# A change to a kernel

A Trainium2 kernel in raw Bass. Each change is traced through the code before it is run; then its result is given, and at the end why.

## The inputs

From the reference program:

~~~python
D_MODEL = 1024
BATCH = 1
SEQ = 1024
DEPTH = 2
DEC_BATCH = 8
DEC_SEQ = 4
PAST_LEN = 8192
PAGE_SIZE = 128
N_EVEN = (DEPTH + 1) // 2
N_ODD = DEPTH // 2
MLA_HEADS = 8
MLA_NOPE = 64
MLA_ROPE = 32
MLA_V = 64
MLA_Q_LORA = 384
MLA_KV_LORA = 256
MLA_WIDTH = MLA_HEADS * MLA_V
MLA_SCALE = (MLA_NOPE + MLA_ROPE) ** -0.5
ROPE_THETA = 10000.0
S5_GROUPS = 32
S5_GROUP_CH = 16
S5_STATE = 64
S5_WIDTH = S5_GROUPS * S5_GROUP_CH
NSA_HEADS = 16
NSA_KV_GROUPS = 2
NSA_REP = NSA_HEADS // NSA_KV_GROUPS
NSA_HEAD_DIM = 64
NSA_WIDTH = NSA_HEADS * NSA_HEAD_DIM
NSA_KV_WIDTH = NSA_KV_GROUPS * NSA_HEAD_DIM
NSA_BLOCK = 64
NSA_TOPK = 16
NSA_WINDOW = 512
NSA_QCHUNK = 64
NSA_SCALE = NSA_HEAD_DIM ** -0.5
FORCED_BONUS = float(NSA_REP + 1)
Q_BLOCK = 128
EPS = 1e-6
EVEN_SIZES = (MLA_Q_LORA, MLA_KV_LORA, MLA_ROPE, MLA_WIDTH, S5_WIDTH, S5_WIDTH)
EVEN_IN = sum(EVEN_SIZES)
ODD_SIZES = (NSA_WIDTH,) + (NSA_KV_WIDTH,) * 6 + (3 * NSA_HEADS, NSA_WIDTH)
ODD_IN = sum(ODD_SIZES)
~~~

The reference program's inputs, by name, type and shape:

~~~text
x_prompt: float32 [1, 1024, 1024]
x_sample: float32 [8, 4, 1024]
cache_mla: float32 [1, 640, 128, 288]
state_s5: float32 [1, 8, 32, 64, 2]
cache_nsa_kv: float32 [1, 640, 128, 4, 2, 64]
state_nsa_win: float32 [1, 8, 512, 2, 2, 64]
page_table: int32 [8, 64]
norm_even: float32 [1, 1024]
w_in_even: float32 [1, 1024, 2208]
mla_g_q: float32 [1, 384]
mla_g_kv: float32 [1, 256]
mla_w_uq: float32 [1, 384, 8, 96]
mla_w_uk: float32 [1, 256, 8, 64]
mla_w_uv: float32 [1, 256, 8, 64]
s5_lambda_re: float32 [1, 32, 64]
s5_lambda_im: float32 [1, 32, 64]
s5_log_dt: float32 [1, 32]
s5_b_re: float32 [1, 32, 64, 16]
s5_b_im: float32 [1, 32, 64, 16]
s5_c_re: float32 [1, 32, 16, 64]
s5_c_im: float32 [1, 32, 16, 64]
s5_d: float32 [1, 32, 16]
s5_w_glu: float32 [1, 512, 512]
s5_b_glu: float32 [1, 512]
w_out_even: float32 [1, 1024, 1024]
norm_odd: float32 [1, 1024]
w_in_odd: float32 [1, 1024, 2864]
nsa_pe_k: float32 [1, 64, 64]
nsa_pe_v: float32 [1, 64, 64]
nsa_phi1_k: float32 [1, 4096, 64]
nsa_phi2_k: float32 [1, 64, 64]
nsa_phi1_v: float32 [1, 4096, 64]
nsa_phi2_v: float32 [1, 64, 64]
w_out_odd: float32 [1, 1024, 1024]
norm_final: float32 [1024]
~~~

## The kernel

This version passes the check below. Parts that the changes do not touch are left out, as marked.

~~~python
from contextlib import ExitStack
import numpy as np
import concourse.bass as bass
import concourse.mybir as mybir
F32 = mybir.dt.float32
I32 = mybir.dt.int32
ALU = mybir.AluOpType
ACT = mybir.ActivationFunctionType
AX = mybir.AxisListType.X
ds = bass.ds
P = 128
D_MODEL, SEQ, DB, DT = 1024, 1024, 8, 4
NS = DB * DT
NTOK = SEQ + NS
NTILE = SEQ // P
KD = D_MODEL // P
PAST, PAGE = 8192, 128
NPAGE = PAST // PAGE
# ... lines 19 to 21 left out
MH, NOPE, ROPE, MV = 8, 64, 32, 64
# ... lines 23 to 29 left out
SG, SC, SN = 32, 16, 64
CH = 8
NCH = SEQ // CH
NPAIR = SG // 2
NH, NG, HD = 16, 2, 64
NR = NH // NG
HQ = HD + 32
NW = NH * HD
KVW = NG * HD
# ... lines 39 to 62 left out
        block = ctx.enter_context(nc.Block())
        @block.sync
        def _(sp):
            sp.dma_start(c["ident"][:], a["c_ident"]).then_inc(s_load, 16)
            sp.dma_start(c["causal"][:], a["c_causal"]).then_inc(s_load, 16)
            sp.dma_start(c["winlow"][:], a["c_winlow"]).then_inc(s_load, 16)
            sp.dma_start(c["pages"][:], a["page_table"].rearrange("b p -> (b p)").unsqueeze(0)).then_inc(s_load, 16)
            sp.wait_ge(s_load, 64)
def even_projection(nc, a, d, c, act_t):
    zaT, zbT, cqT, ckvT, krT = (act_t[k] for k in ("zaT", "zbT", "cqT", "ckvT", "krT"))
    with ExitStack() as ctx:
        ctx.callback(nc.all_engine_barrier)
        def sb(name, shape):
            return ctx.enter_context(nc.sbuf_tensor(name, shape, F32))
# ... lines 77 to 92 left out
        S = {n: cleared(nc, ctx, "ev_s_" + n) for n in names}
        bank = c["bank"]
        with nc.Block() as block:
            @block.sync
            def _(sp):
                for k in range(KD):
                    sp.dma_start(w[:, k, :], a["w_in_even"][0, k * P:(k + 1) * P, :]).then_inc(s_w, 16)
                sp.dma_start(g[:], a["norm_even"][0].rearrange("(k p) -> p k", p=P), allow_slow_non_contiguous=True).then_inc(s_w, 16)
                sp.dma_start(gq[:], a["mla_g_q"][0].rearrange("(k p) -> p k", p=P), allow_slow_non_contiguous=True).then_inc(s_w, 16)
                sp.dma_start(gkv[:], a["mla_g_kv"][0].partition_broadcast(P)).then_inc(s_w, 16)
                sp.wait_ge(s_w, 16 * (KD + 3))
        def tile(n, tok0, prompt, i):
            with nc.Block() as block:
                @block.sync
                def _(sp):
# ... lines 108 to 111 left out
                    dst = a["o_mla_rows_prompt"][0, 0, ds(tok0, n), :] if prompt else a["o_mla_rows_sample"][0].rearrange("b t r -> (b t) r")
                    sp.dma_start(dst, rows[:n]).then_inc(S["out"], 16)
                    sp.wait_ge(S["u"], 4)
                    for e in range(4):
                        if prompt:
                            dst = d["u"][ds(P * e, P), :, ds(i * (P // CH), P // CH)]
                            sp.dma_start(dst, uS[:, e, :].rearrange("p (j k) -> p j k", j=CH)).then_inc(S["out"], 16)
# ... lines 119 to 136 left out
                def _(pe):
                    pe.wait_ge(S["rs"], 2)
                    for k in range(KD):
                        t = nc.tensor.transpose(bank[:, k // 4, (k % 4) * n:(k % 4 + 1) * n], h[:n, k * P:(k + 1) * P], c["ident"][:n, :n])
# ... lines 141 to 154 left out
                        t = nc.tensor.transpose(bank[:, 7, k * n:(k + 1) * n], cqn[:n, k * P:(k + 1) * P], c["ident"][:n, :n])
                    pe.wait_ge(S["rows"], 1)
                    for k in range(2):
                        t = nc.tensor.transpose(bank[:, 0, k * n:(k + 1) * n], rows[:n, k * P:(k + 1) * P], c["ident"][:n, :n])
                    t = nc.tensor.transpose(bank[:QD, 0, 2 * n:3 * n], rows[:n, ROW - QD:ROW], c["ident"][:n, :n])
# ... lines 160 to 205 left out
        with nc.Fori(0, NTILE) as i:
            tile(P, i * P, True, i)
            next_iteration(nc, S.values())
        tile(NS, SEQ, False, None)
def attention(nc, c, block, S, buf, units, qT, kdim):
# ... lines 211 to 216 stand in the diff
        return bank[:, 2 * (u % 2):2 * (u % 2) + 2, :].rearrange("p a b -> p (a b)")
    pT_ps = bank[:, 4:6, :].rearrange("p a b -> p (a b)")
    def o_ps(u):
        return bank[:, 6, (u % 2) * HD:(u % 2 + 1) * HD]
    @block.tensor
# ... lines 222 to 228 stand in the diff
            for lo in range(0, w, 512):
                hi = min(w, lo + 512)
                t = nc.tensor.matmul(scores_ps(u)[:, lo:hi], qT[:kdim, unit["q0"]:unit["q0"] + P], unit["kT"][:, lo:hi], start=True, stop=True)
            t.then_inc(S["sc"], 1)
        def values(u):
# ... lines 234 to 237 left out
            for b in range(unit["nblk"]):
                t = nc.tensor.transpose(pT_ps[:, b * P:(b + 1) * P], p[:, u % 2, b * P:(b + 1) * P], c["ident"][:])
            t.then_inc(S["tr"], 1)
        def weighted(u):
# ... lines 242 to 244 left out
                pe.wait_ge(S["o"], u - 1)
            for lo in range(0, P, HD):
                for b in range(unit["nblk"]):
                    t = nc.tensor.matmul(o_ps(u)[lo:lo + HD], pT[:, u % 2, b * P + lo:b * P + lo + HD], unit["v"](b), start=b == 0, stop=b == unit["nblk"] - 1)
            t.then_inc(S["pv"], 1)
# ... lines 250 to 255 stand in the diff
            if u >= 1:
                weighted(u - 1)
# ... lines 258 to 265 stand in the diff
                act.wait_ge(S["tr"], u - 1)
# ... lines 267 to 272 stand in the diff
        def maximum(u):
            dve.wait_ge(S["sc"], u + 1)
            for lo, m in units[u]["masks"]:
                link(nc.vector.tensor_tensor(scores_ps(u)[:, lo:lo + P], scores_ps(u)[:, lo:lo + P], m, ALU.add))
            nc.vector.tensor_reduce(nmax[:, u % 2:u % 2 + 1], scores_ps(u)[:, :width(u)], AX, ALU.max, negate=True).then_inc(S["mx"], 1)
        def turned(u):
# ... lines 279 to 282 left out
                dve.wait_ge(S["pv"], u - 1)
            nc.vector.tensor_copy(pT[:, u % 2, :width(u)], pT_ps[:, :width(u)]).then_inc(S["pT"], 1)
        def out(u):
            dve.wait_ge(S["pv"], u + 1)
            dve.wait_ge(S["rd"], u + 1)
            units[u]["finish"](o_ps(u), rden[:, u % 2:u % 2 + 1], link).then_inc(S["o"], 1)
# ... lines 289 to 294 stand in the diff
                out(u - 1)
            turned(u)
        out(n - 1)
        dve.wait_ge(S["o"], n)
ATT_SEMS = ["qk", "sc", "mx", "exp", "tr", "rd", "pT", "pv", "o", "dv"]
def mla_prompt(nc, a, d, c, act_t):
    cqT, ckvT, krT, oa, qlat, qrope = (act_t[k] for k in ("cqT", "ckvT", "krT", "oa", "qlat", "qrope"))
    bank = c["bank"]
    with ExitStack() as ctx:
        ctx.callback(nc.all_engine_barrier)
        def sb(name, shape):
            return ctx.enter_context(nc.sbuf_tensor(name, shape, F32))
# ... lines 307 to 315 left out
        buf = {"p": sb("mp_p", [P, 2, SEQ]), "pT": sb("mp_pT", [P, 2, SEQ]), "nmax": sb("mp_nmax", [P, 2]),
               "den": sb("mp_den", [P, 2]), "rden": sb("mp_rden", [P, 2])}
        S = {n: cleared(nc, ctx, "mp_s_" + n) for n in ["tab", "w", "pre", "ev"] + ATT_SEMS}
        half = ROPE // 2
        with nc.Block() as block:
            @block.sync
            def _(sp):
                sp.dma_start(cosT[NOPE:QD], a["c_rope_cosT"]).then_inc(S["tab"], 16)
                sp.dma_start(sinT[NOPE:QD], a["c_rope_sinT"]).then_inc(S["tab"], 16)
                sp.wait_ge(S["tab"], 32)
        with nc.Fori(0, MH) as h:
            with nc.Block() as block:
                @block.sync
                def _(sp):
                    uq = a["mla_w_uq"][0].rearrange("(k p) h e -> p k h e", p=P)
                    sp.dma_start(wq[:, :, 0:QD], uq[:, :, ds(h, 1), :].rearrange("p k h e -> p k (h e)")).then_inc(S["w"], 16)
                    for lo, src in ((QD, NOPE + half), (QD + half, NOPE)):
                        sp.dma_start(wq[:, :, lo:lo + half], uq[:, :, ds(h, 1), src:src + half].rearrange("p k h e -> p k (h e)")).then_inc(S["w"], 16)
                    for dst, src in ((wk, a["mla_w_uk"]), (wv, a["mla_w_uv"])):
                        sp.dma_start(dst[:], src[0].rearrange("(k p) h e -> p k h e", p=P)[:, :, ds(h, 1), :].rearrange("p k h e -> p k (h e)")).then_inc(S["w"], 16)
                parts = ((0, 512), (512, 512), (SEQ, NS))
                def pe_before(pe):
# ... lines 338 to 348 left out
                        t = nc.tensor.transpose(bank[:NOPE, 7, k * P:(k + 1) * P], wk[:, k, :], c["ident"][:])
# ... lines 350 to 359 left out
                def dve_before(dve, link):
# ... lines 361 to 372 left out
                    for j in range(2):
                        dve.wait_ge(S["pre"], 5 + j)
                        nc.vector.tensor_copy(krT[:NOPE, j * 512:(j + 1) * 512], bank[:NOPE, 2 * j, :]).then_inc(S["qk"], 1)
                    dve.wait_ge(S["pre"], 7)
                    link(nc.vector.tensor_copy(qlat[:, :, ds(h, 1), :].rearrange("p k h t -> p k (h t)"), bank[:, 4, 0:2 * NS].rearrange("p (k t) -> p k t", k=2)))
                    nc.vector.tensor_copy(qrope[NOPE:QD, ds(h, 1), :].rearrange("p h t -> p (h t)"), qT[NOPE:QD, SEQ:NTOK]).then_inc(S["qk"], 1)
                def finish(i):
                    def f(o, r, link):
                        return nc.vector.tensor_scalar(oa[:, i, ds(h * MV, MV)], o, r, None, ALU.mult)
# ... lines 382 to 384 left out
                buf.update(pe_before=pe_before, dve_before=dve_before, qk_ready=3)
                attention(nc, c, block, S, buf, units, qT, QD)
            next_iteration(nc, [s for n, s in S.items() if n != "tab"])
def mla_sample(nc, a, d, c, act_t):
    ckvT, krT, oa, qlat, qrope = (act_t[k] for k in ("ckvT", "krT", "oa", "qlat", "qrope"))
    bank = c["bank"]
    NQ = MH * DT
    GP = 4
    NG4 = NPAGE // GP
    with ExitStack() as ctx:
        ctx.callback(nc.all_engine_barrier)
        def sb(name, shape):
            return ctx.enter_context(nc.sbuf_tensor(name, shape, F32))
# ... lines 398 to 417 left out
        names = ["new", "q", "tr", "kT", "kR", "sc", "s", "mx", "exp", "pt", "pT", "pv", "ol", "olt", "dv", "done"]
        S = {n: cleared(nc, ctx, "ms_s_" + n) for n in names}
        s_group = [cleared(nc, ctx, f"ms_s_group{i}") for i in range(NG4)]
        def load_group(eng, b, gi):
            pages = [eng.value_load(c["pages"][0:1, ds(b * NPAGE + GP * gi + j, 1)], min_val=0, max_val=POOL - 1) for j in range(GP)]
            for j, page in enumerate(pages):
                eng.dma_start(pg[:, GP * gi + j, :], a["cache_mla"][0, ds(page, 1)].rearrange("a p r -> (a p) r")).then_inc(s_group[gi], 16)
        def load_next(eng, b, queue):
            nxt = eng.snap((b + 1) % DB)
            for gi in range(queue, NG4, 2):
                eng.wait_ge(S["pv"], gi + 1)
                eng.sem_clear(s_group[gi])
                load_group(eng, nxt, gi)
        with nc.Block() as block:
            @block.sync
# ... lines 433 to 440 stand in the diff
                nc.vector.memset(knew[:NOPE], 0.0).then_inc(S["done"], 1)
                dve.wait_ge(S["done"], 2)
        with nc.Fori(0, DB) as b:
            with nc.Block() as block:
                @block.sync
                def _(sp):
                    sp.dma_start(new[:], a["o_mla_rows_sample"][0, ds(b, 1)].rearrange("b t r -> (b t) r")).then_inc(S["new"], 16)
                    load_next(sp, b, 0)
                @block.scalar
                def _(act):
                    for gi in range(NG4):
                        act.wait_ge(S["tr"], gi + 1)
                        if gi >= 2:
                            act.wait_ge(S["sc"], gi - 1)
                        nc.scalar.activation(rT[:QD, gi % 2, :], bank[:QD, 3 * (gi % 2) + 2, :], ACT.Copy).then_inc(S["kR"], 1)
                        if gi >= 1:
                            act.wait_ge(S["sc"], gi)
                            nc.scalar.activation(s[:, (gi - 1) * 512:gi * 512], bank[:NQ, 6 + (gi - 1) % 2, :], ACT.Copy).then_inc(S["s"], 1)
                    act.wait_ge(S["sc"], NG4)
# ... lines 460 to 462 left out
                    nc.scalar.activation(sn[:], sn[:], ACT.Exp, bias=nmax[:], accum_out=gden[:, NG4:NG4 + 1]).then_inc(S["exp"], 1)
                    for gi in range(NG4):
                        nc.scalar.activation(s[:, gi * 512:(gi + 1) * 512], s[:, gi * 512:(gi + 1) * 512], ACT.Exp, bias=nmax[:],
# ... lines 466 to 468 left out
                def _(pe):
                    def turn(gi):
# ... lines 471 to 474 left out
                        for j in range(GP):
                            for k in range(2):
                                nc.tensor.transpose(bank[:, 3 * (gi % 2) + k, j * P:(j + 1) * P], pg[:, GP * gi + j, k * P:(k + 1) * P], c["ident"][:])
                            t = nc.tensor.transpose(bank[:QD, 3 * (gi % 2) + 2, j * P:(j + 1) * P], pg[:, GP * gi + j, ROW - QD:ROW], c["ident"][:])
                        t.then_inc(S["tr"], 1)
                    def score(gi):
# ... lines 481 to 487 left out
                        nc.tensor.matmul(o, qr[:QD, :], rT[:QD, gi % 2, :], start=False, stop=True).then_inc(S["sc"], 1)
# ... lines 489 to 498 left out
                    nc.tensor.matmul(o, qr[:QD, :], knew[:QD, :], start=False, stop=True).then_inc(S["sc"], 1)
# ... lines 500 to 504 left out
                            t = nc.tensor.transpose(bank[:, 1 + gi % 2, j * NQ:(j + 1) * NQ], s[:, (GP * gi + j) * P:(GP * gi + j + 1) * P], c["ident"][:NQ, :NQ])
                        t.then_inc(S["pt"], 1)
                    pe.wait_ge(S["exp"], 1)
                    nc.tensor.transpose(bank[:DT, 3, 0:NQ], sn[:], c["ident"][:NQ, :NQ]).then_inc(S["pt"], 1)
# ... lines 509 to 522 left out
                        t = nc.tensor.transpose(bank[:, 5, k * NQ:(k + 1) * NQ], ol[:, k * P:(k + 1) * P], c["ident"][:NQ, :NQ])
                    t.then_inc(S["olt"], 1)
                @block.vector
                def _(dve):
# ... lines 527 to 531 left out
                    for gi in range(NG4):
                        dve.wait_ge(S["tr"], gi + 1)
                        if gi >= 2:
                            dve.wait_ge(S["sc"], gi - 1)
# ... lines 536 to 542 left out
                    dve.wait_ge(S["sc"], NG4 + 1)
# ... lines 544 to 567 left out
            def _(sp):
                for gi in range(NG4):
                    sp.wait_ge(s_group[gi], 16 * GP)
                for k in range(2):
                    sp.dma_start(wv[k], a["mla_w_uv"][0, k * P:(k + 1) * P].rearrange("p h e -> p (h e)")).then_inc(s_w, 16)
            @block.tensor
            def _(pe):
                pe.wait_ge(s_w, 48)
                for h in range(MH):
                    for k in range(2):
                        t = nc.tensor.matmul(bank[:NS, 0, h * MV:(h + 1) * MV], olT[:, k, h].rearrange("p b t -> p (b t)"), wv[k][:, h * MV:(h + 1) * MV],
                                             start=k == 0, stop=k == 1)
                t.then_inc(S["pv"], 1)
            @block.vector
            def _(dve):
                dve.wait_ge(S["pv"], 1)
                nc.vector.tensor_copy(oa[:NS, NTILE, :], bank[:NS, 0, :]).then_inc(S["ol"], 1)
                dve.wait_ge(S["ol"], 1)
def s5_matrices(nc, a, d, c, m):
    bank = c["bank"]
    with ExitStack() as ctx:
        ctx.callback(nc.all_engine_barrier)
        def sb(name, shape):
            return ctx.enter_context(nc.sbuf_tensor(name, shape, F32))
# ... lines 592 to 621 left out
        with nc.Block() as block:
# ... lines 623 to 642 left out
            def _(pool):
                nc.gpsimd.memset(toep[:], 0.0).then_inc(s_zero, 1)
            @block.scalar
            def _(act):
                act.wait_ge(s_ld, 16 * NLOAD)
                nc.scalar.activation(w[:, 0], ldt[:], ACT.Exp).then_inc(s_act, 1)
                act.wait_ge(s_arg, 1)
                nc.scalar.activation(w[:, 2], w[:, 1], ACT.Exp).then_inc(s_act, 1)
                act.wait_ge(s_arg, 2)
                nc.scalar.activation(m["rot"][:, 1], w[:, 4], ACT.Sin).then_inc(s_act, 1)
                nc.scalar.activation(w[:, 5], w[:, 4], ACT.Sin, scale=0.5).then_inc(s_act, 1)
# ... lines 654 to 658 left out
                        t = nc.tensor.transpose(bank[:, 0, (2 * i + hf) * P:(2 * i + hf + 1) * P], c_in[:, i, hf, :], c["ident"][:])
# ... lines 660 to 663 left out
                        t = nc.tensor.transpose(bank[:, 4 * i + k // 4, (k % 4) * P:(k % 4 + 1) * P], xb[:, i, k].rearrange("p j q -> p (j q)"), c["ident"][:])
# ... lines 665 to 677 left out
            def _(dve):
# ... lines 679 to 734 left out
                cx = [cT[:, i].unsqueeze(2).broadcast_to((P, NPAIR, CH + 1, SC)) for i in range(2)]
# ... lines 736 to 754 left out
def s5_prompt(nc, a, d, c, m, hlast):
    bank = c["bank"]
# ... lines 757 to 759 left out
    with ExitStack() as ctx:
        ctx.callback(nc.all_engine_barrier)
        def sb(name, shape):
            return ctx.enter_context(nc.sbuf_tensor(name, shape, F32))
# ... lines 764 to 773 left out
        S = {n: cleared(nc, ctx, "sp_s_" + n) for n in names}
# ... lines 775 to 810 left out
                def _(act):
                    for q4 in range(4):
                        act.wait_ge(S["y"], q4 + 1)
                        nc.scalar.activation(y[:, 4 * q4:4 * q4 + 4, :].rearrange("p g k -> p (g k)"), bank[:, 4 + q4, :], ACT.Gelu_apprx_tanh).then_inc(S["g"], 1)
# ... lines 815 to 859 left out
def s5_sample(nc, a, d, c, m, hlast):
    bank = c["bank"]
    out, binT, toep = m["out"], m["binT"], m["toep"]
    LO = P - DT * SC
    with ExitStack() as ctx:
        ctx.callback(nc.all_engine_barrier)
        def sb(name, shape):
            return ctx.enter_context(nc.sbuf_tensor(name, shape, F32))
# ... lines 868 to 876 left out
        S = {n: cleared(nc, ctx, "ss_s_" + n) for n in names}
# ... lines 878 to 894 left out
                    x = nc.tensor.transpose(bank[:, 0, i * P:(i + 1) * P], st_in[:, :, i], c["ident"][:])
# ... lines 896 to 909 left out
                    nc.tensor.transpose(bank[:, 4, i * P:(i + 1) * P], hl[:, i].rearrange("p b k -> p (b k)"), c["ident"][:])
                    x = nc.tensor.transpose(bank[:NPAIR, 5, i * P:(i + 1) * P], hlast[:, i, :], c["ident"][:])
                x.then_inc(S["stt"], 1)
            @block.scalar
            def _(act):
                act.wait_ge(S["y"], 1)
                for r in range(2):
                    nc.scalar.activation(y[LO:P].rearrange("p (k r) b -> p r k b", r=2)[:, r], bank[LO:P, 6 + r, 0:NPAIR * DB].rearrange("p (k b) -> p k b", b=DB),
                                         ACT.Gelu_apprx_tanh).then_inc(S["g"], 1)
# ... lines 919 to 938 left out
def even_output(nc, a, d, c, act_t):
    zaT, zbT, oa = act_t["zaT"], act_t["zbT"], act_t["oa"]
    bank = c["bank"]
    with ExitStack() as ctx:
        ctx.callback(nc.all_engine_barrier)
        def sb(name, shape):
            return ctx.enter_context(nc.sbuf_tensor(name, shape, F32))
# ... lines 946 to 957 left out
        S = {n: cleared(nc, ctx, "eo_s_" + n) for n in names}
        with nc.Block() as block:
            @block.sync
            def _(sp):
                sp.dma_start(wg[:], a["s5_w_glu"][0].rearrange("(k p) n -> p k n", p=P)).then_inc(s_wg, 16)
                sp.dma_start(bg[:], a["s5_b_glu"][0].rearrange("(k p) -> p k", p=P), allow_slow_non_contiguous=True).then_inc(s_wg, 16)
                for k in range(KD):
                    sp.dma_start(wo[:, k], a["w_out_even"][0, k * P:(k + 1) * P, :]).then_inc(s_wo, 16)
# ... lines 966 to 968 left out
                def _(sp):
                    sp.wait_ge(s_wg, 32)
                    if j < 2:
                        for i in range(CH):
                            src = d["y"].rearrange("(e p) i k -> p e i k", p=P)[:, :, i, j * 64:(j + 1) * 64]
                            sp.dma_start(gT[:, :, i * 64:(i + 1) * 64], src).then_inc(S["g"], 16)
                    else:
                        sp.dma_start(gT[:, :, 0:NS], d["ys"].rearrange("(e p) t b -> p e (t b)", p=P)).then_inc(S["g"], 16)
                @block.tensor
                def _(pe):
                    pe.wait_ge(S["g"], 16 * (CH if j < 2 else 1))
                    pe.wait_ge(s_wg, 32)
                    for e in range(4):
                        for k in range(4):
                            t = nc.tensor.matmul(bank[:, e, :n], wg[:, k, e * P:(e + 1) * P], gT[:, k, :n], start=k == 0, stop=k == 3)
                        t.then_inc(S["mm"], 1)
                @block.scalar
                def _(act):
                    for e in range(4):
                        act.wait_ge(S["mm"], e + 1)
                        if e >= 2:
                            act.wait_ge(S["dv"], 2 * (e - 1))
                        nc.scalar.activation(sg[:, e % 2, :n], bank[:, e, :n], ACT.Sigmoid, bias=bg[:, e:e + 1]).then_inc(S["sg"], 1)
# ... lines 992 to 1007 left out
                def _(sp):
                    src = a["x_prompt"][0, ds(tok0, n), :] if prompt else a["x_sample"].rearrange("b t d -> (b t) d")
                    sp.dma_start(x[:n], src).then_inc(S["x"], 16)
                    sp.wait_ge(S["x1"], 2)
                    sp.dma_start(d["x1"][ds(tok0, n), :], x1[:n]).then_inc(S["st"], 16)
                    sp.wait_ge(S["st"], 16)
# ... lines 1014 to 1018 left out
                        t = nc.tensor.transpose(bank[:, 0, k * n:(k + 1) * n], sg[:n, 0, k * P:(k + 1) * P], c["ident"][:n, :n])
# ... lines 1020 to 1027 left out
                def _(act):
                    nc.scalar.activation(sg[:n, 0, :], oa[:n, ds(i, 1), :].rearrange("p i e -> p (i e)"), ACT.Copy).then_inc(S["T"], 1)
                    nc.scalar.activation(mixb[:, :, :n], zbT[:, :, ds(tok0, n)], ACT.Copy).then_inc(S["mix"], 1)
                @block.vector
                def _(dve):
                    dve.wait_ge(S["T"], 2)
                    nc.vector.tensor_tensor(mixa[:, :, :n], bank[:, 0, :4 * n].rearrange("p (k t) -> p k t", k=4), zaT[:, :, ds(tok0, n)], ALU.mult).then_inc(S["mix"], 1)
                    dve.wait_ge(S["x"], 16)
                    for hf in range(2):
                        dve.wait_ge(S["o"], hf + 1)
                        cols = slice(hf * 512, (hf + 1) * 512)
                        nc.vector.tensor_tensor(x1[:n, cols], bank[:n, 1 + hf, :], x[:n, cols], ALU.add).then_inc(S["x1"], 1)
# ... lines 1040 to 1043 left out
def odd_projection(nc, a, d, c, o):
    kv, ksT, kwT, gate, kTs = (o[k] for k in ("kv", "ksT", "kwT", "gate", "kTs"))
    bank = c["bank"]
    chunks = ((0, 512), (512, 6 * KVW + 3 * NH), (6 * KVW + 3 * NH, 6 * KVW + 3 * NH + 512), (6 * KVW + 3 * NH + 512, ODD_TOK))
    with ExitStack() as ctx:
        ctx.callback(nc.all_engine_barrier)
        def sb(name, shape):
            return ctx.enter_context(nc.sbuf_tensor(name, shape, F32))
# ... lines 1052 to 1062 left out
        S = {n: cleared(nc, ctx, "op_s_" + n) for n in names}
# ... lines 1064 to 1067 left out
            def _(dve):
                for dst in (ksT, kwT):
                    nc.vector.memset(dst[HD:HQ], 0.0).then_inc(s_zero, 1)
# ... lines 1071 to 1080 left out
        def tile(n, tok0, i, prompt):
            with nc.Block() as block:
# ... lines 1083 to 1101 left out
                def _(pool):
                    if prompt:
                        pool.wait_ge(S["tk"], 2)
                        nc.gpsimd.tensor_copy(kv[:, ds(i, 1), :].rearrange("p i c -> p (i c)"), tk[:]).then_inc(S["kv"], 1)
# ... lines 1106 to 1118 left out
                def _(pe):
                    pe.wait_ge(S["rs"], 2)
                    for k in range(KD):
                        t = nc.tensor.transpose(bank[:, k // 4, (k % 4) * n:(k % 4 + 1) * n], h[:n, k * P:(k + 1) * P], c["ident"][:n, :n])
# ... lines 1123 to 1134 left out
                    if prompt:
                        for j in range(4):
                            lo = (2 * KVW if j < 2 else 4 * KVW) + (j % 2) * HD
                            t = nc.tensor.transpose(bank[:HD, 0, j * n:(j + 1) * n], tk[:n, lo:lo + HD], c["ident"][:n, :n])
                    else:
                        for j in range(2):
                            t = nc.tensor.transpose(bank[:, 0, j * n:(j + 1) * n], tk[:n, (2 + 2 * j) * KVW:(3 + 2 * j) * KVW], c["ident"][:n, :n])
# ... lines 1142 to 1172 left out
def compress(nc, a, d, c, o):
    kv, kcT, vc, kcp, vcp = (o[k] for k in ("kv", "kcT", "vc", "kcp", "vcp"))
    bank = c["bank"]
    HP = NPAGE // 2
    with ExitStack() as ctx:
        ctx.callback(nc.all_engine_barrier)
        def sb(name, shape):
            return ctx.enter_context(nc.sbuf_tensor(name, shape, F32))
# ... lines 1181 to 1190 left out
        S = {n: cleared(nc, ctx, "cm_s_" + n) for n in names}
# ... lines 1192 to 1206 left out
        with nc.Block() as block:
            @block.gpsimd
            def _(pool):
                nc.gpsimd.memset(phi[:], 0.0).then_inc(s_zero, 1)
            @block.sync
            def _(sp):
                load_half(sp, 0, 0, 0)
            @block.scalar
            def _(act):
                load_half(act, 1, 0, 0)
                act.wait_ge(s_zero, 1)
                for half in range(2):
                    rows = slice(half * BLK, (half + 1) * BLK)
                    for kind, (p1, p2, pe) in enumerate((("nsa_phi1_k", "nsa_phi2_k", "nsa_pe_k"), ("nsa_phi1_v", "nsa_phi2_v", "nsa_pe_v"))):
                        act.dma_start(phi[rows, kind, :, half * HD:(half + 1) * HD], a[p1][0].rearrange("(r x) m -> r x m", x=HD)).then_inc(s_w, 16)
# ... lines 1222 to 1247 left out
                    t = nc.tensor.transpose(bank[:2 * NTILE, 6, gg * HD:(gg + 1) * HD], vT[:, gg, :], c["ident"][:HD, :HD])
                t.then_inc(S["out"], 1)
            @block.vector
            def _(dve):
                nc.vector.memset(vcp[:], 0.0).then_inc(S["dv"], 1)
                dve.wait_ge(S["dv"], 1)
                dve.wait_ge(S["out"], 1)
                for half in range(2):
                    for kind, dst in ((0, kcp[:HD]), (1, vT[:])):
                        nc.vector.tensor_copy(dst[:, :, half * NTILE:(half + 1) * NTILE],
                                              bank[:HD, 4 + half, kind * 2 * NTILE:(kind + 1) * 2 * NTILE].rearrange("p (i g) -> p g i", g=NG)).then_inc(S["ev"], 1)
                dve.wait_ge(S["out"], 2)
                nc.vector.tensor_copy(vcp[:2 * NTILE], bank[:2 * NTILE, 6, 0:NG * HD]).then_inc(S["ev"], 1)
        next_iteration(nc, S.values())
        with nc.Fori(0, DB) as b:
            with nc.Block() as block:
                @block.sync
                def _(sp):
                    load_half(sp, 0, b, 1)
                    sp.wait_ge(S["acc"], 2)
                    sp.sem_clear(s_half[0][0])
                    load_half(sp, 0, sp.snap((b + 1) % DB), 0)
# ... lines 1270 to 1305 left out
                def _(dve):
                    dve.wait_ge(S["out"], 4)
                    for half in range(2):
                        nc.vector.tensor_copy(kcT[:, ds(b, 1), half * NPAGE:(half + 1) * NPAGE].rearrange("p b j -> p (b j)"), bank[:, 4 + half, 0:NPAGE]).then_inc(S["ev"], 1)
                        nc.vector.tensor_copy(vc[:, ds(b, 1), half, :].rearrange("p b c -> p (b c)"), bank[:NPAGE, 6 + half, 0:KVW]).then_inc(S["ev"], 1)
# ... lines 1311 to 1313 left out
            def _(sp):
                for queue in range(2):
                    sp.wait_ge(s_half[0][queue], 16 * QP)
def nsa_prompt(nc, a, d, c, o):
    kv, ksT, kwT, gate, kcp, vcp, oall = (o[k] for k in ("kv", "ksT", "kwT", "gate", "kcp", "vcp", "oall"))
    bank = c["bank"]
    NC = 2 * NTILE
    with ExitStack() as ctx:
        ctx.callback(nc.all_engine_barrier)
        def sb(name, shape):
            return ctx.enter_context(nc.sbuf_tensor(name, shape, F32))
        qT = sb("np_q", [P, SEQ])
        gh = sb("np_gh", [P, 3, NTILE])
        cmask = sb("np_cmask", [P, NTILE, NC])
        sc = sb("np_sc", [P, NTILE, NC])
        cm = sb("np_cm", [P, 3, NTILE])
        pcT = sb("np_pcT", [P, SEQ])
        coef = sb("np_coef", [P, 2])
        buf = {"p": sb("np_p", [P, 2, SEQ]), "pT": sb("np_pT", [P, 2, SEQ]), "nmax": sb("np_nmax", [P, 2]),
# ... lines 1333 to 1335 left out
        S = {n: cleared(nc, ctx, "np_s_" + n) for n in ["q", "cs", "cx", "ce", "cp", "ct", "ctt", "cv"] + ATT_SEMS}
        with nc.Block() as block:
            @block.sync
            def _(sp):
                sp.dma_start(cmask[:], a["c_cmask"]).then_inc(s_tab, 16)
                sp.wait_ge(s_zero, 2)
                for gg in range(NG):
                    sp.dma_start(kcp[HD:HD + 1, gg, :], a["c_cpos"]).then_inc(s_tab, 16)
                sp.wait_ge(s_tab, 48)
            @block.vector
            def _(dve):
                nc.vector.memset(qT[HD:HQ], 0.0).then_inc(s_zero, 1)
                nc.vector.memset(kcp[HD:HQ], 0.0).then_inc(s_zero, 1)
                nc.vector.memset(pcT[:], 0.0).then_inc(s_zero, 1)
                dve.wait_ge(s_zero, 3)
        for gg in range(NG):
            with nc.Fori(gg * NR, (gg + 1) * NR) as h:
                with nc.Block() as block:
                    @block.sync
                    def _(sp):
                        sp.dma_start(qT[:HD, :], d["qT"][ds(h * HD, HD), 0:SEQ]).then_inc(S["q"], 16)
                        sp.dma_start(qT[HD:HD + 1, :], a["c_slope"][ds(h, 1), :]).then_inc(S["q"], 16)
                    def pe_before(pe):
                        pe.wait_ge(S["q"], 32)
# ... lines 1360 to 1399 stand in the diff
                    for i in range(NTILE):
                        units.append({"q0": i * P, "nblk": i + 1, "kT": ksT[:HQ, gg, :], "masks": [(i * P, c["causal"][:])], "finish": finish(i, 1),
                                      "v": lambda b: kv[:, b, 3 * KVW + gg * HD:3 * KVW + (gg + 1) * HD]})
                    for i in range(NTILE):
                        b0 = max(0, i - WIN // P)
# ... lines 1405 to 1411 stand in the diff
    kTs, kcT, vc = (o[k] for k in ("kTs", "kcT", "vc"))
    bank = c["bank"]
    NQ = NH * DT
    GP = 4
    NG4 = NPAGE // GP
    SEL = NBLK + 1
    with ExitStack() as ctx:
        ctx.callback(nc.all_engine_barrier)
        def sb(name, shape):
            return ctx.enter_context(nc.sbuf_tensor(name, shape, F32))
# ... lines 1422 to 1438 left out
        pcT = sb("ns_pcT", [NPAGE, 2, NQ])
# ... lines 1440 to 1456 left out
        names = ["q", "new", "cs", "cx", "ce", "pc", "pcT", "imp", "sel", "co", "tr", "kT", "sc", "s", "mx", "exp", "pt", "pT", "pv", "ob", "st", "dv",
                 "wt", "wk", "ws", "wx", "we", "wp", "wpT", "wo", "nk", "ep"]
        S = {n: cleared(nc, ctx, "ns_s_" + n) for n in names}
        s_group = [cleared(nc, ctx, f"ns_s_group{i}") for i in range(NG4)]
        def load_group(eng, b, gi):
            pages = [eng.value_load(c["pages"][0:1, ds(b * NPAGE + GP * gi + j, 1)], min_val=0, max_val=POOL - 1) for j in range(GP)]
            for j, page in enumerate(pages):
                eng.dma_start(pg[:, GP * gi + j, :], a["cache_nsa_kv"][0, ds(page, 1)].rearrange("a p k g d -> (a p) (k g d)")[:, 2 * KVW:4 * KVW]).then_inc(s_group[gi], 16)
        def load_next(eng, b, queue):
            nxt = eng.snap((b + 1) % DB)
            for gi in range(queue, NG4, 2):
                eng.wait_ge(S["pv"], gi + 1)
                eng.sem_clear(s_group[gi])
                load_group(eng, nxt, gi)
        with nc.Block() as block:
            @block.scalar
            def _(act):
                for dst, key in ((calibi, "c_calibi"), (bonus, "c_bonus"), (balibi, "c_balibi"), (kalibi, "c_kalibi"), (nalibi, "c_nalibi"),
                                 (walibi, "c_walibi"), (same, "c_same")):
# ... lines 1476 to 1485 stand in the diff
                nc.vector.memset(q[:], 0.0).then_inc(s_zero, 1)
                dve.wait_ge(s_zero, 1)
        with nc.Fori(0, DB) as b:
            with nc.Block() as block:
                @block.sync
                def _(sp):
                    sp.dma_start(win[:], a["state_nsa_win"][0, ds(b, 1)].rearrange("b (i p) k g d -> p (b i) (k g d)", p=P)).then_inc(S["new"], 16)
                    sp.dma_start(vnew[:, 0, :], a["o_nsa_rows_sample"][0, ds(b, 1)].rearrange("b t k g d -> (b t) (k g d)")[:, 3 * KVW:4 * KVW]).then_inc(S["new"], 16)
                    sp.dma_start(vnew[:, 1, :], a["o_nsa_win_sample"][0, ds(b, 1), WIN - DT:WIN].rearrange("b t k g d -> (b t) (k g d)")[:, KVW:2 * KVW]).then_inc(S["new"], 16)
                    load_next(sp, b, 0)
                @block.scalar
                def _(act):
                    act.wait_ge(S["cx"], 1)
                    nc.scalar.activation(pc[:], pc[:], ACT.Exp, bias=st[:, 0:1], accum_out=st[:, 1:2]).then_inc(S["ce"], 1)
                    act.wait_ge(S["wx"], 1)
                    nc.scalar.activation(sw[:], sw[:], ACT.Exp, bias=wmax[:, 2:3], accum_out=wden[:, 0:1]).then_inc(S["we"], 1)
                    nc.scalar.activation(sn[:, 1], sn[:, 1], ACT.Exp, bias=wmax[:, 2:3], accum_out=wden[:, 1:2]).then_inc(S["we"], 1)
                    for gi in range(NG4):
                        act.wait_ge(S["tr"], gi + 1)
                        if gi >= 2:
                            act.wait_ge(S["sc"], gi - 1)
                        nc.scalar.activation(kT[:, gi % 2, :], bank[:, gi % 2, :], ACT.Copy).then_inc(S["kT"], 1)
                    act.wait_ge(S["mx"], NG4 + 2)
                    nc.scalar.activation(sn[:, 0], sn[:, 0], ACT.Exp, bias=st[:, 4:5], accum_out=gden[:, NG4:NG4 + 1]).then_inc(S["exp"], 1)
                    for gi in range(NG4):
                        cols = slice(gi * 512, (gi + 1) * 512)
                        nc.scalar.activation(s[:, cols], s[:, cols], ACT.Exp, bias=st[:, 4:5], accum_out=gden[:, gi:gi + 1]).then_inc(S["exp"], 1)
# ... lines 1513 to 1517 left out
                def _(pe):
                    ident = c["ident"]
# ... lines 1520 to 1525 left out
                    for i in range(WIN // P):
                        t = nc.tensor.transpose(bank[:, 6, i * P:(i + 1) * P], win[:, i, 0:KVW], ident[:])
# ... lines 1528 to 1532 left out
                    for half in range(2):
                        t = nc.tensor.transpose(bank[:NPAGE, 6, half * NQ:(half + 1) * NQ], pc[:, half * NPAGE:(half + 1) * NPAGE], ident[:NQ, :NQ])
# ... lines 1535 to 1543 left out
                    for gi in range(NG4):
# ... lines 1545 to 1549 left out
                        nc.tensor.matmul(bank[:NQ, 2 + gi % 2, :], q[:], kT[:, gi % 2, :], start=True, stop=True).then_inc(S["sc"], 1)
                        if gi == 2:
                            pe.wait_ge(S["pcT"], 2)
# ... lines 1553 to 1558 left out
                            nc.tensor.transpose(bank[:DT, 6, 256:256 + NQ], sn[:, 1], ident[:NQ, :NQ]).then_inc(S["wp"], 1)
# ... lines 1560 to 1571 left out
                    nc.tensor.transpose(bank[:DT, 6, 0:NQ], sn[:, 0], ident[:NQ, :NQ]).then_inc(S["pt"], 1)
# ... lines 1573 to 1584 left out
                def _(dve):
                    link = Chain(dve, S["dv"])
                    V = nc.vector
                    def output(branch, b_ix, r, col=0):
                        for gg in range(NG):
                            rows = slice(gg * NQ // 2, (gg + 1) * NQ // 2)
                            V.tensor_scalar(ob[rows, branch, :], bank[rows, b_ix, col + gg * HD:col + (gg + 1) * HD], r[rows], None, ALU.mult).then_inc(S["ob"], 1)
                    for gg in range(NG):
                        rows = slice(gg * HD, (gg + 1) * HD)
                        V.tensor_copy(q[rows, gg * NQ // 2:(gg + 1) * NQ // 2].rearrange("p (r t) -> p r t", t=DT), qall[rows, :, ds(b * DT, DT)]).then_inc(S["q"], 1)
                    dve.wait_ge(S["cs"], 1)
                    link(V.tensor_tensor(pc[:], bank[:NQ, 4, 0:NBLK], calibi[:], ALU.add))
                    V.tensor_reduce(st[:, 0:1], pc[:], AX, ALU.max, negate=True).then_inc(S["cx"], 1)
# ... lines 1598 to 1601 left out
                    dve.wait_ge(S["ce"], 1)
# ... lines 1603 to 1619 left out
                    V.tensor_copy(vcb[:].rearrange("p f c -> p (f c)"), vc[:, ds(b, 1), :, :].rearrange("p b f c -> p (b f c)")).then_inc(S["pcT"], 1)
                    V.tensor_copy(pcT[:].rearrange("p f m -> p (f m)"), bank[:NPAGE, 6, 0:2 * NQ]).then_inc(S["pcT"], 1)
# ... lines 1622 to 1662 left out
            def _(sp):
                for gi in range(NG4):
                    sp.wait_ge(s_group[gi], 16 * GP)
def odd_output(nc, a, d, c, o):
    gate, oall = o["gate"], o["oall"]
    bank = c["bank"]
    with ExitStack() as ctx:
        ctx.callback(nc.all_engine_barrier)
        def sb(name, shape):
            return ctx.enter_context(nc.sbuf_tensor(name, shape, F32))
# ... lines 1673 to 1684 left out
        S = {n: cleared(nc, ctx, "oo_s_" + n) for n in names}
# ... lines 1686 to 1696 left out
        def tile(n, tok0, i, prompt):
            with nc.Block() as block:
                @block.sync
                def _(sp):
                    sp.dma_start(z[:n], d["z"][ds(tok0, n), :]).then_inc(S["ld"], 16)
                    sp.dma_start(x[:n], d["x1"][ds(tok0, n), :]).then_inc(S["ld"], 16)
                    sp.wait_ge(S["y"], 1)
                    dst = a["o_y_prompt"][0, ds(tok0, n), :] if prompt else a["o_y_sample"].rearrange("b t d -> (b t) d")
                    sp.dma_start(dst, y[:n]).then_inc(S["st"], 16)
                    sp.wait_ge(S["st"], 16)
# ... lines 1707 to 1710 left out
                        t = nc.tensor.transpose(bank[:, k // 4, (k % 4) * n:(k % 4 + 1) * n], m[:n, k * P:(k + 1) * P], c["ident"][:n, :n])
# ... lines 1712 to 1718 left out
                def _(act):
                    act.wait_ge(S["x2"], 2)
                    nc.scalar.activation(y[:n], x[:n], ACT.Square, accum_out=st[:n, 0:1]).then_inc(S["ss"], 1)
                    act.wait_ge(S["ms"], 1)
                    nc.scalar.activation(st[:n, 2:3], st[:n, 1:2], ACT.Sqrt).then_inc(S["sd"], 1)
# ... lines 1724 to 1753 left out
def build(nc, a):
# ... lines 1755 to 1764 left out
    with ExitStack() as ctx:
        def sb(name, shape, dt=F32):
            return ctx.enter_context(nc.sbuf_tensor(name, shape, dt))
        c = {"ident": sb("ident", [P, P]), "causal": sb("causal", [P, P]), "winlow": sb("winlow", [P, P]),
             "pages": sb("pages", [1, DB * NPAGE], I32),
             "bank": ctx.enter_context(nc.psum_tensor("bank", [P, 8, 512], F32))}
        load_constants(nc, a, c)
        with ExitStack() as even:
            def ev(name, shape):
                return even.enter_context(nc.sbuf_tensor(name, shape, F32))
# ... lines 1775 to 1780 left out
            with ExitStack() as s5:
                def sm(name, shape):
                    return s5.enter_context(nc.sbuf_tensor(name, shape, F32))
# ... lines 1784 to 1791 left out
        with ExitStack() as odd:
            def od(name, shape):
                return odd.enter_context(nc.sbuf_tensor(name, shape, F32))
            o = {"gate": od("gate", [P, NTILE + 1, 3 * NH]), "kTs": od("kTs", [P, 2, NS]), "kcT": od("kcT", [P, DB, NBLK]),
                 "vc": od("vc", [NPAGE, DB, 2, KVW])}
            with ExitStack() as keys:
                def ky(name, shape):
                    return keys.enter_context(nc.sbuf_tensor(name, shape, F32))
# ... lines 1800 to 1803 left out
                o["oall"] = odd.enter_context(nc.sbuf_tensor("oall", [P, NTILE, NW], F32, side="right"))
# ... lines 1805 to 1807 left out
def constants():
# ... lines 1809 to 1811 left out
    half = ROPE // 2
# ... lines 1813 to 1868 left out
~~~

## The check

Each version is built for the chip and then run in the instruction-level simulator with its race detector on. The run must end, and the outputs must be finite and agree with the reference within bounds. A version can fail by a data race, a semaphore race, a deadlock, NaN or inf, wrong values, a read of memory that it has not written, or a refusal by the build. The simulator fills memory that was never written with NaN and refuses most reads of bytes that still belong to an earlier tile.

## Change 1, to the kernel above

~~~diff
--- before.py
+++ after.py
@@ -211,6 +211,7 @@
     bank = c["bank"]
     p, pT, nmax, den, rden = (buf[k] for k in ("p", "pT", "nmax", "den", "rden"))
     n = len(units)
+    side = buf.get("side", {})
     def width(u):
         return units[u]["nblk"] * P
     def scores_ps(u):
@@ -222,7 +223,8 @@
     def _(pe):
         def scores(u):
             unit = units[u]
-            pe.wait_ge(S["qk"], buf["qk_ready"])
+            if buf["qk_ready"]:
+                pe.wait_ge(S["qk"], buf["qk_ready"])
             if u >= 2:
                 pe.wait_ge(S["exp"], u - 1)
             w = width(u)
@@ -250,6 +252,8 @@
         buf["pe_before"](pe)
         scores(0)
         for u in range(n):
+            if ("pe", u) in side:
+                side["pe", u](pe)
             if u + 1 < n:
                 scores(u + 1)
             values(u)
@@ -258,8 +262,6 @@
         weighted(n - 1)
     @block.scalar
     def _(act):
-        if "act_before" in buf:
-            buf["act_before"](act)
         for u in range(n):
             act.wait_ge(S["mx"], u + 1)
             if u >= 2:
@@ -267,6 +269,8 @@
                 act.wait_ge(S["rd"], u - 1)
             nc.scalar.activation(p[:, u % 2, :width(u)], scores_ps(u)[:, :width(u)], ACT.Exp, bias=nmax[:, u % 2:u % 2 + 1],
                                  accum_out=den[:, u % 2:u % 2 + 1]).then_inc(S["exp"], 1)
+            if ("act", u) in side:
+                side["act", u](act)
     @block.vector
     def _(dve):
         link = Chain(dve, S["dv"])
@@ -289,6 +293,8 @@
         buf["dve_before"](dve, link)
         maximum(0)
         for u in range(n):
+            if ("dve", u) in side:
+                side["dve", u](dve, link)
             if u + 1 < n:
                 maximum(u + 1)
             if u >= 1:
@@ -433,8 +439,12 @@
             def _(sp):
                 sp.dma_start(mask[:], a["c_mla_new"]).then_inc(s_w, 16)
                 sp.wait_ge(s_w, 16)
-                for gi in range(NG4):
+                for gi in range(0, NG4, 2):
                     load_group(sp, 0, gi)
+            @block.scalar
+            def _(act):
+                for gi in range(1, NG4, 2):
+                    load_group(act, 0, gi)
             @block.vector
             def _(dve):
                 nc.vector.memset(qr[:NOPE], 0.0).then_inc(S["done"], 1)
@@ -1360,40 +1370,59 @@
                         for i in range(NTILE):
                             t = nc.tensor.matmul(bank[:, 7, i * NC:(i + 1) * NC], qT[:HQ, i * P:(i + 1) * P], kcp[:HQ, gg, :], start=True, stop=True)
                         t.then_inc(S["cs"], 1)
-                        pe.wait_ge(S["cp"], 1)
-                        for i in range(NTILE):
-                            t = nc.tensor.transpose(bank[:NC, 4 + i // 4, (i % 4) * P:(i % 4 + 1) * P], sc[:, i, :], c["ident"][:])
-                        t.then_inc(S["ct"], 1)
-                        pe.wait_ge(S["ctt"], 1)
-                        for i in range(NTILE):
-                            for lo in range(0, P, HD):
-                                t = nc.tensor.matmul(bank[lo:lo + HD, 7, i * HD:(i + 1) * HD], pcT[:, i * P + lo:i * P + lo + HD], vcp[:, gg * HD:(gg + 1) * HD], start=True, stop=True)
-                        t.then_inc(S["cv"], 1)
-                    def act_before(act):
-                        act.wait_ge(S["cx"], 1)
-                        nc.scalar.activation(sc[:], sc[:], ACT.Exp).then_inc(S["ce"], 1)
                     def dve_before(dve, link):
+                        link(nc.vector.tensor_copy(gh[:], gate[:, 0:NTILE, :].rearrange("p i (b h) -> p b i h", b=3)[:, :, :, ds(h, 1)].rearrange("p b i h -> p b (i h)")))
+                    def cmp_max(dve, link):
                         V = nc.vector
-                        link(V.tensor_copy(gh[:], gate[:, 0:NTILE, :].rearrange("p i (b h) -> p b i h", b=3)[:, :, :, ds(h, 1)].rearrange("p b i h -> p b (i h)")))
                         dve.wait_ge(S["cs"], 1)
                         link(V.tensor_tensor(sc[:], bank[:, 7, 0:NTILE * NC].rearrange("p (i n) -> p i n", i=NTILE), cmask[:], ALU.add))
                         link(V.tensor_reduce(cm[:, 0], sc[:], AX, ALU.max))
                         link(V.tensor_scalar(cm[:, 0], cm[:, 0], -1e20, None, ALU.max))
                         V.tensor_tensor(sc[:], sc[:], cm[:, 0].unsqueeze(2).broadcast_to((P, NTILE, NC)), ALU.subtract).then_inc(S["cx"], 1)
+                    def cmp_exp(act):
+                        act.wait_ge(S["cx"], 1)
+                        nc.scalar.activation(sc[:], sc[:], ACT.Exp).then_inc(S["ce"], 1)
+                    def cmp_norm(dve, link):
+                        V = nc.vector
                         dve.wait_ge(S["ce"], 1)
                         link(V.tensor_reduce(cm[:, 1], sc[:], AX, ALU.add))
                         link(V.tensor_scalar(cm[:, 1], cm[:, 1], 1e-30, None, ALU.max))
                         link(V.reciprocal(cm[:, 2], cm[:, 1]))
                         link(V.tensor_tensor(cm[:, 2], cm[:, 2], gh[:, 0], ALU.mult))
                         V.tensor_tensor(sc[:], sc[:], cm[:, 2].unsqueeze(2).broadcast_to((P, NTILE, NC)), ALU.mult).then_inc(S["cp"], 1)
-                        dve.wait_ge(S["ct"], 1)
-                        V.tensor_copy(pcT[:NC], bank[:NC, 4:6, :].rearrange("p b t -> p (b t)")).then_inc(S["ctt"], 1)
+                    def cmp_turn(half):
+                        def f(pe):
+                            pe.wait_ge(S["cp"], 1)
+                            if half:
+                                pe.wait_ge(S["ctt"], 1)
+                            for i in range(4):
+                                t = nc.tensor.transpose(bank[:NC, 7, i * P:(i + 1) * P], sc[:, 4 * half + i, :], c["ident"][:])
+                            t.then_inc(S["ct"], 1)
+                        return f
+                    def cmp_turned(half):
+                        def f(dve, link):
+                            dve.wait_ge(S["ct"], half + 1)
+                            nc.vector.tensor_copy(pcT[:NC, half * 512:(half + 1) * 512], bank[:NC, 7, :]).then_inc(S["ctt"], 1)
+                        return f
+                    def cmp_values(pe):
+                        pe.wait_ge(S["ctt"], 2)
+                        for i in range(NTILE):
+                            for lo in range(0, P, HD):
+                                t = nc.tensor.matmul(bank[lo:lo + HD, 7, i * HD:(i + 1) * HD], pcT[:, i * P + lo:i * P + lo + HD], vcp[:, gg * HD:(gg + 1) * HD], start=True, stop=True)
+                        t.then_inc(S["cv"], 1)
+                    def cmp_add(dve, link):
                         dve.wait_ge(S["cv"], 1)
-                        V.tensor_copy(oall[:, :, ds(h * HD, HD)], bank[:, 7, :].rearrange("p (i x) -> p i x", i=NTILE)).then_inc(S["qk"], 1)
+                        dve.wait_ge(S["o"], NTILE)
+                        dst = oall[:, :, ds(h * HD, HD)]
+                        link(nc.vector.tensor_tensor(dst, bank[:, 7, :].rearrange("p (i x) -> p i x", i=NTILE), dst, ALU.add))
+                    side = {("dve", 0): cmp_max, ("act", 0): cmp_exp, ("dve", 1): cmp_norm, ("pe", 2): cmp_turn(0), ("dve", 3): cmp_turned(0),
+                            ("pe", 4): cmp_turn(1), ("dve", 5): cmp_turned(1), ("pe", 6): cmp_values, ("dve", NTILE + 1): cmp_add}
                     def finish(i, branch):
                         def f(o_ps, r, link):
                             link(nc.vector.tensor_tensor(coef[:, 0:1], r, gh[:, branch, i:i + 1], ALU.mult))
                             dst = oall[:, i, ds(h * HD, HD)]
+                            if branch == 1:
+                                return nc.vector.tensor_scalar(dst, o_ps, coef[:, 0:1], None, ALU.mult)
                             return nc.vector.scalar_tensor_tensor(out=dst, in0=o_ps, scalar=coef[:, 0:1], in1=dst, op0=ALU.mult, op1=ALU.add)
                         return f
                     units = []
@@ -1405,7 +1434,7 @@
                         masks = [((i - b0) * P, c["causal"][:])] + ([(0, c["winlow"][:])] if i >= WIN // P else [])
                         units.append({"q0": i * P, "nblk": i - b0 + 1, "kT": kwT[:HQ, gg, b0 * P:], "masks": masks, "finish": finish(i, 2),
                                       "v": lambda b, b0=b0: kv[:, b0 + b, 5 * KVW + gg * HD:5 * KVW + (gg + 1) * HD]})
-                    buf.update(pe_before=pe_before, act_before=act_before, dve_before=dve_before, qk_ready=1)
+                    buf.update(pe_before=pe_before, dve_before=dve_before, qk_ready=0, side=side)
                     attention(nc, c, block, S, buf, units, qT, HQ)
                 next_iteration(nc, S.values())
 def nsa_sample(nc, a, d, c, o):
@@ -1476,10 +1505,12 @@
                     act.dma_start(dst[:], a[key]).then_inc(s_w, 16)
                 for gg in range(NG):
                     act.dma_start(qall[gg * HD:(gg + 1) * HD], d["qT"].rearrange("(g r x) t -> g x r t", g=NG, x=HD)[gg][:, :, SEQ:NTOK]).then_inc(s_w, 16)
+                for gi in range(1, NG4, 2):
+                    load_group(act, 0, gi)
                 act.wait_ge(s_w, 16 * 9)
             @block.sync
             def _(sp):
-                for gi in range(NG4):
+                for gi in range(0, NG4, 2):
                     load_group(sp, 0, gi)
             @block.vector
             def _(dve):
~~~

### Trace

1. Hunks in order.
- `attention`, top: new `side = buf.get("side", {})`.
- `scores`: the wait on `S["qk"]` becomes conditional on `buf["qk_ready"]`.
- PE loop: `side["pe", u]` runs before `scores(u + 1)`.
- ACT: `act_before` goes; `side["act", u]` runs after the exp of unit u.
- DVE loop: `side["dve", u]` runs before `maximum(u + 1)`.
- `mla_sample` first block: even page groups load on SP, odd on ACT; touches `pg`, `s_group[gi]`, `c["pages"]`.
- `nsa_prompt`: the compressed branch is split into side pieces; touches bank 7, `sc`, `cm`, `gh`, `pcT`, `oall`, and `cs cx ce cp ct ctt cv o`. Banks 4 and 5 leave this branch. `finish(i, 1)` overwrites `oall` instead of adding.
- `buf.update`: `qk_ready=0, side=side`.
- `nsa_sample` first block: the same even/odd load split.

2. MLA use of `attention`. Its `buf` has no "side" key, so the dict is empty; `qk_ready=3` keeps the wait. Its `buf.update(pe_before=..., dve_before=..., qk_ready=3)` had no `act_before`. Nothing changes there.

3. What did the removed qk wait protect in `nsa_prompt`? `scores(0)` reads `qT[:HQ]`, and `pe_before` has `pe.wait_ge(S["q"], 32)`, covering both DMAs. Row HD and the zeros below come from those DMAs and the setup memset, which ends with `dve.wait_ge(s_zero, 3)`. `ksT` and `kwT` are from an earlier phase. Scores write banks 0-1 for u even, 2-3 for u odd; the earlier head's readers end with the block, and the same cross-head boundary serves `qT` itself. Banks 4-5 were shared by the old compressed transposes and `pT_ps`; the new branch does not use them. `oall` is ordered separately, step 7. No printed wait or increment of qk remains in this phase, so `qk_ready=0` cannot strand anything.

4. Bank 7 ownership. `attention` uses 0-3, 4-5 and 6, so bank 7 belongs only to the branch. Sequence:
- PE writes columns 0:128 (8 x 16), increments cs to 1.
- DVE `cmp_max` waits cs 1, reads with a `link`, and later increments cx.
- PE `cmp_turn(0)` waits cp 1. cp follows ce, which follows cx, which follows the linked read. It writes 4 x 128 = 512 fp32 columns, exactly one 2 KiB bank, ct = 1.
- DVE copies to `pcT[:NC, 0:512]`, ctt = 1.
- PE `cmp_turn(1)` waits ctt 1, reads `sc` slots 4..7, ct = 2.
- DVE copies 512:1024, ctt = 2.
- PE `cmp_values` waits ctt 2 and writes 8 x 64 = 512 columns, cv = 1.
- DVE `cmp_add` waits cv 1.
Every change of side on bank 7 has a completion wait. Can these starts damage the open accumulation in bank 6? The Trainium skill's PSUM page says `first_mm` clears bits only in the bank written and the quadrants touched; bank 7 is separate, and the side calls also run between whole groups. Closed.

5. Deadlock? Orders: PE does side(u), scores(u+1), values(u), weighted(u-1). DVE does side(u), maximum(u+1), out(u-1), turned(u). ACT does exp(u), side(u).
- u=0: DVE `maximum(0)` precedes `cmp_max`, which needs cs, issued before scores(0). ACT exp(0) needs mx 1, then cx 1, both early in DVE.
- u=1: DVE `cmp_norm` needs ce 1, which needs only exp(0) and cx. cp = 1 follows.
- u=2: PE waits cp, produced at the start of DVE trip 1. DVE trip 1 start needs turned(0), hence PE values(0), already issued.
- u=3: DVE waits ct 1 from PE trip 2 start. ACT exp(3) waits mx 4, given in DVE trip 2; PE is not waiting on DVE trip 3 there.
- u=4: PE waits ctt 1 from DVE trip 3 start. DVE gets there after turned(2), needing PE values(2).
- u=5: DVE waits ct 2 from PE trip 4 start.
- u=6: PE waits ctt 2 from DVE trip 5 start.
- u=9: DVE waits cv 1 from PE trip 6, and o 8.
Each dependency points to an earlier trip. n = 16, so all keys are visited.

6. Is `dve.wait_ge(S["o"], NTILE)` reachable and exact? Before side(9), trips 1..8 issued out(0)..out(7): eight increments. out(8) comes later in trip 9. So value 8 is met by precisely the eight branch-1 results, with no other source able to satisfy it early.

7. `oall` read-after-write. Branch 1 now uses `tensor_scalar(dst, o_ps, coef...)`, writing slots 0..7 before anyone reads that head's columns. `cmp_add` reads all eight after o 8. The VectorE page warns that same-engine order does not make a read-after-write safe, so the semaphore matters, and it is present. out(8) then adds into slot 0; `cmp_add` is wrapped in `link`, the helper on which many dependent DVE pairs here rest (its body is left out). Sum: compressed + selected + window, each once, gated by `gh[:, 0]`, `[:, 1]`, `[:, 2]`. `gh` is linked in `dve_before`. Values agree apart from addition order.

8. `coef` is reused by successive `finish` calls; the link orders its write before the read as scalar. A following overwrite after the earlier consumer is the existing pattern, with `turned` and then the rd wait in `out` between. The change adds no closer reuse: `cmp_add` and the other side pieces do not touch `coef`.

9. `sc`, `cm`, `pcT`. `sc` goes DVE (cx), ACT (ce), DVE (cp), PE. `cmp_norm` writes `cm[:, 1]` after the subtract reading `cm[:, 0]` is complete, through cx and ce. `pcT` rows 16..127 are zeroed in setup, rows 0..15 are written in both halves before `cmp_values` reads columns 0..1023. No unwritten bytes.

10. Operand legality. `cmp_add`: one PSUM fp32 input `[P, 8, 64]`, one SBUF input of the same shape, output SBUF; one PSUM tensor input is allowed. Transpose: `sc[:, i, :]` `[128, 16]` to `bank[:16, 7, 128 columns]`. The new tensor_scalar has the form used in `mla_prompt`. Fine.

11. Page groups on ACT. `range(0, 16, 2)` plus `range(1, 16, 2)` covers each of 16 groups once; each issues 4 DMAs, reaching 64 = 16 * GP. Could group DMAs from two engines share a semaphore? Each `s_group[gi]` has one issuer. `c["pages"]` was loaded with `sp.wait_ge(s_load, 64)` in an earlier phase. `pg` slots are disjoint. In `mla_sample`, SP's mask wait has no bearing on pages. `load_next(..., queue)` strides by 2; the ACT call for queue 1 is in lines left out, but it waits on pv before clearing, after PE used the group.

12. Are the clears of `s_group` ordered with an ACT increment? The body of `cleared` is left out. The same helper makes `S["done"]`, incremented by DVE in that very block, so it already has to serve engines other than SP. ACT loads 8 x 4 = 32 page values, against 64 that SP loaded before; the in-loop stride of 2 has the same size. In `nsa_sample` ACT waits `16 * 9` on `s_w` only: 7 tables + 2 `qall` = 9, unaffected by group DMAs.

13. Weighing. No fault is found. The riskiest new access is `cmp_add` reading and rewriting `oall` amid the unit results, closed by `dve.wait_ge(S["o"], NTILE)` and its link; next is bank 7's four reuses, closed by cp, ctt 1, ctt 2 and cv. Residual risk sits in the unseen `cleared` helper and ACT's early loads. The forecast is a pass.

Verdict before the run: it passes the check (chance of passing: 90 in 100).

### Result

The version passed the check.

## Why change 1 passed

A near version failed with a data race:

~~~text
RaceCondition: Single-core race (core 0)
READ(oall) without proper synchronization with prior op WRITE(oall) which is DVE instruction #1848, but this READ is only synchronized with DVE instructions through #1847.
Prior Instruction I-10621 : DVE TensorScalarPtr out=[dt.float32@oall_set:R[DVE_tmp_10619][[8192, 128], [1, 64]]] in=[dt.float32@bank_set+3136:[[4096, 128], [1, 64]], dt.float32@np_coef_set:[[2, 128], [1, 1]]] op0=AluOpType.mult reverse0=False op1=AluOpType.bypass reverse1=False apply_transpose=False is_tensor_scalar_addr=False is_scalar_tensor_tensor=False is_tensor_tensor_scan=False negate_second_output=False  update:S[np_s_o]++1
[cut]
~~~

From that version to this one:

~~~diff
--- before.py
+++ after.py
@@ -1413,4 +1413,5 @@
                     def cmp_add(dve, link):
                         dve.wait_ge(S["cv"], 1)
+                        dve.wait_ge(S["o"], NTILE)
                         dst = oall[:, :, ds(h * HD, HD)]
                         link(nc.vector.tensor_tensor(dst, bank[:, 7, :].rearrange("p (i x) -> p i x", i=NTILE), dst, ALU.add))
~~~

Compressed attention used to write `oall` first. Now `finish(i, 1)` writes it with a `tensor_scalar`, and `cmp_add`, at `("dve", NTILE + 1)`, reads and rewrites the head's columns of all eight slots.

The easiest break is the last branch-1 write. DVE trip 8 issues `out(7)`, which increments only `S["o"]`, so the `link` inside `finish` covers the `coef` write but not this result. Trip 9 begins with `cmp_add`. `cv` comes from `cmp_values` in PE trip 6, before unit 7 is weighted, so it says nothing about that write. `dve.wait_ge(S["o"], NTILE)` needs 8, and exactly `out(0)` to `out(7)` have been issued by then.

The near version lacks only that line. The message names the pair: I-10621 writes `oall` with `update:S[np_s_o]++1`, while the read is synchronized only through #1847, one short of #1848. Its input `bank_set+3136` is 6 × 512 + 64, the odd half of bank 6, which fits unit 7.

The message supplies the checker's rule: a read must be synchronized with an earlier write even on the same engine. The Trainium skill's VectorE page likewise says DRAIN does not make same-engine read-after-write safe. It also says one intervening DVE op removed the stale read; here the `turned(8)` copy intervenes. The near version's result on a chip is not run.

The trace in hindsight. The forecast was right. Steps 6 and 7 decided it: eight increments precede `cmp_add`, and the wait for 8 orders its read.

Step 5 is false where it says "Each dependency points to an earlier trip". `cmp_exp` in ACT trip 0 waits for `cx` from DVE trip 0, and `turned(u)` needs `values(u)` of the same trip. Each is issued earlier within that trip, so no cycle forms.

Step 7 rested on the left-out body of `link`, step 11 on the left-out queue-1 call, and step 12 on the left-out body of `cleared`. The pass settles those doubts for the checker only. The trace named no second fault.

To carry over. To the next such change: when an initial write to an accumulation buffer moves to another operation, check that a wait or an explicit drain orders the first read-modify-write after this writer's last write, even when both run on VectorE; here the wait is on `S["o"]`, the semaphore that this writer itself increments, at the count reached by its last write.
